# A change to a kernel

A Trainium2 kernel in raw Bass. Each change is traced through the code before it is run; then its result is given, and at the end why.

## The inputs

From the reference program:

~~~python
D_MODEL = 1024
BATCH = 1
SEQ = 256
DEPTH = 2
DEC_BATCH = 8
DEC_SEQ = 4
PAST_LEN = 2048
PAGE_SIZE = 128
D_MIX = D_MODEL
D_RET = D_MIX // 2
D_CONV = D_MIX - D_RET
N_RET_HEADS = 4
HEAD_DK = D_RET // N_RET_HEADS
HEAD_DV = D_RET // N_RET_HEADS
RET_CHUNK = 128
ROPE_BASE = 10000.0
CONV_WIDTH = 31
N_EXPERTS = 16
N_GROUPS = 4
EXPERTS_PER_GROUP = N_EXPERTS // N_GROUPS
TOP_K = 2
D_FF_EXPERT = D_MODEL
MOE_BLOCK = 128
N_MOD = 6
EPS = 1e-6
D_IN = 4 * D_RET + 2 * D_CONV
kernel_name = "hybrid_retention_conformer_grouped_moe_step"
_drawn_inputs = setup_inputs
def setup_inputs(seed: int = 0) -> dict:
    key = jax.random.key(seed)
    ks = jax.random.split(key, 24)
    L, D, E, F = DEPTH, D_MODEL, N_EXPERTS, D_FF_EXPERT
    def nrm(k, shape, s):
        return jax.random.normal(k, shape, jnp.float32) * s
    return {
        "x_prompt": nrm(ks[0], (BATCH, SEQ, D), 1.0),
        "x_sample": nrm(ks[1], (DEC_BATCH, DEC_SEQ, D), 1.0),
        "state_ret": nrm(ks[2], (L, DEC_BATCH, N_RET_HEADS, HEAD_DK, HEAD_DV), 0.5),
        "state_conv": nrm(ks[3], (L, DEC_BATCH, CONV_WIDTH - 1, D_CONV), 0.5),
        "c_prompt": nrm(ks[4], (BATCH, D), 1.0),
        "c_sample": nrm(ks[5], (DEC_BATCH, D), 1.0),
        "w_mod": nrm(ks[6], (L, D, N_MOD * D), 0.5 * D ** -0.5),
        "b_mod": nrm(ks[7], (L, N_MOD * D), 0.02),
        "g_mix_norm": 1.0 + nrm(ks[8], (L, D), 0.02),
        "w_in": nrm(ks[9], (L, D, D_IN), D ** -0.5),
        "w_conv": nrm(ks[10], (L, CONV_WIDTH, D_CONV), CONV_WIDTH ** -0.5),
        "b_conv": nrm(ks[11], (L, D_CONV), 0.02),
        "g_conv_ln": 1.0 + nrm(ks[12], (L, D_CONV), 0.02),
        "b_conv_ln": nrm(ks[13], (L, D_CONV), 0.02),
        "g_ret_gn": 1.0 + nrm(ks[14], (L, D_RET), 0.02),
        "w_out": nrm(ks[15], (L, D_MIX, D), D_MIX ** -0.5),
        "g_ffn_norm": 1.0 + nrm(ks[16], (L, D), 0.02),
        "w_router": nrm(ks[17], (D, E), D ** -0.5),
        "b_router": nrm(ks[18], (E,), 0.01),
        "w_exp_gate": nrm(ks[19], (L, E, D, F), D ** -0.5),
        "w_exp_up": nrm(ks[20], (L, E, D, F), D ** -0.5),
        "w_exp_down": nrm(ks[21], (L, E, F, D), F ** -0.5),
        "g_final": 1.0 + nrm(ks[22], (D,), 0.02),
    }
def setup_inputs(seed=0):
    import zlib
    import numpy as np
    out = dict(_drawn_inputs(seed))
    spreads = {}
    factors = {'g_conv_ln': 3.086,
     'b_conv_ln': 3.09,
     'g_ret_gn': 4.585,
     'g_final': 7.989,
     'b_router': 2.68}
    for name, (base, spread) in spreads.items():
        noise = np.random.default_rng([zlib.crc32(name.encode()), seed]).standard_normal(out[name].shape)
        drawn = base * np.exp(spread * noise) if base else spread * noise
        out[name] = __import__('jax').numpy.asarray(drawn.astype(out[name].dtype))
    for name, factor in factors.items():
        out[name] = (out[name] * factor).astype(out[name].dtype)
    return out
~~~

## The kernel

This version passes the check below. Parts that the changes do not touch are left out, as marked.

~~~python
import math
from contextlib import ExitStack
import numpy as np
import concourse.bass as bass
from concourse import mybir
L, D, SEQ, B, T_DEC = 2, 1024, 256, 8, 4
NS = B * T_DEC
T = SEQ + NS
P = 128
KC = D // P
TILES = [(0, P), (P, P), (2 * P, NS)]
H, DH = 4, 128
D_RET, D_CONV = 512, 512
CT = D_CONV // P
TAPS, HIST = 31, 30
PAST = 2048
E, GROUPS, EPG = 16, 4, 4
# ... lines 18 to 20 left out
NC = 1 + B
# ... lines 22 to 24 left out
UK = 2
UQ = KC // UK
FRING = HIST + SEQ
SRING = HIST + T_DEC
R_GMIX, R_GFFN, R_BMOD, R_BCONV, R_GCLN, R_BCLN, R_GRET, R_GFIN, NROWS = 0, 8, 16, 64, 68, 72, 76, 80, 88
M_SH1, M_SC1, M_GT1, M_SH2, M_SC2, M_GT2 = 0, 8, 16, 24, 32, 40
NMB = NMOD * KC
LG = [math.log(1.0 - 2.0 ** (-5.0 - h)) for h in range(H)]
CDEC_P = [math.exp(P * g) for g in LG]
CDEC_S = [math.exp(T_DEC * g) for g in LG]
CONST = [("ident", 128), ("tri", 128), ("ones", 128), ("fold", 2 * NC), ("decay", 4 * 128), ("sdecay", 4 * NS),
         ("cos", T), ("sin", T), ("qdec", 4 * (P + NS)), ("kdec", 12), ("smask", B), ("iota", 2 * BLK),
         ("ekey", E), ("gkey", GROUPS), ("valid", 3)]
COFF, _o = {}, 0
for _n, _w in CONST:
# ... lines 40 to 45 stand in the diff
    c["ident"] = np.eye(P)
    c["tri"] = (i[:, None] < i[None, :]).astype(float)
    c["ones"] = np.ones((P, P))
    fold = np.zeros((P, 2, NC))
    for r in range(P):
        if r % 32 < NC:
# ... lines 52 to 55 left out
    c["decay"] = np.stack([np.where(rel >= 0, np.exp(np.maximum(rel, 0) * g), 0.0) * scale for g in LG], 1).reshape(P, -1)
    s = np.arange(NS)
    srel = s[None, :] - s[:, None]
    same = (s[None, :] // T_DEC == s[:, None] // T_DEC) & (srel >= 0)
# ... lines 60 to 65 left out
    pos = np.concatenate([np.arange(SEQ), PAST + s % T_DEC]).astype(np.float32)
# ... lines 67 to 69 left out
    qi = np.concatenate([np.arange(P) + 1, s % T_DEC + 1])
    c["qdec"] = np.broadcast_to(np.stack([np.exp(qi * g) for g in LG]).reshape(1, -1), (P, 4 * (P + NS)))
    kd = np.zeros((P, 3, 4))
    for h, g in enumerate(LG):
        kd[:, 0, h] = kd[:, 1, h] = np.exp((P - 1 - i) * g) * scale
        kd[:NS, 2, h] = np.exp((T_DEC - 1 - s % T_DEC) * g) * scale
    c["kdec"] = kd.reshape(P, -1)
    sm = np.zeros((P, B))
    sm[s, s // T_DEC] = 1.0
# ... lines 79 to 86 left out
class Chain:
    def __init__(self, eng, sem):
        self.eng, self.sem, self.n = eng, sem, 0
    def link(self, ins):
        ins.then_inc(self.sem, 1)
        self.n += 1
        self.eng.wait_ge(self.sem, self.n)
def hybrid_step_kernel(nc, x_prompt, x_sample, state_ret, state_conv, c_prompt, c_sample, w_mod, b_mod, g_mix_norm,
# ... lines 95 to 100 left out
    with ctx:
# ... lines 102 to 104 left out
        xT = sb("xT", [P, KC, T])
        hT = sb("hT", [P, KC, T])
        big = sb("big", [P, KC, T])
        cst = sb("cst", [P, NCONST])
        vecT = sb("vecT", [P, L, NROWS])
        wcT = sb("wcT", [P, L, TAPS * CT])
        mod = sb("mod", [P, NMB, NC])
        wr = sb("wr", [P, KC, E])
        brow = sb("brow", [P, E])
        condT = sb("condT", [P, KC, 32])
        stat = sb("stat", [P, 2, T])
# ... lines 116 to 121 left out
        qm = sb("qm", [P, H, B * NS])
# ... lines 123 to 125 left out
        ps = ctx.enter_context(nc.psum_tensor("ps", [P, 8, 512], f32))
# ... lines 127 to 143 left out
        x_tok = cut("setup", 3, D)
        c_tok = cut("setup", D)
        c_sig = cut("setup", D)
        vrows = cut("setup", L, P)
        wcrows = cut("setup", L, P)
# ... lines 149 to 152 left out
        cT = cut("mix", CT, T)
# ... lines 154 to 161 left out
        vmask = cut("mix", D)
# ... lines 163 to 165 left out
        cbt = arena[:, used["mix"] - D - H * P - 1024:used["mix"] - D - H * P] \
            .rearrange("p (a b) -> p a b", a=2)
        cbt_start = used["mix"] - D - H * P - 1024
# ... lines 169 to 173 left out
        vc = proj[:, 8:12, 0:SEQ].rearrange("p h (c e) -> p h c e", c=2)
        head_mean, smp_mean = rt[:, 15, 0:3 * H].rearrange("p (a h) -> p a h", a=3), rt[:, 15, 3 * H:3 * H + 1]
        S_a = big[:, :, :].rearrange("p a b -> p (a b)")[:, 0:2 * B * DH]
# ... lines 177 to 182 left out
        h2tok = cut("moe", 3, D)
# ... lines 184 to 193 left out
        selw = cut("moe", 3, 2 * BLK)
        selw1 = cut("moe", 3, 2 * BLK)
        selT = cut("moe", T)
        assert used["moe"] <= cbt_start
# ... lines 198 to 213 stand in the diff
        tick = sem("tick")
        mix_over, layer_done = sem("mix_over"), sem("layer_done")
        mix_names = """h_scaled h2_scaled var_ready rstd_ready sh_ready hs_ready h_ready cb_trans cb_copied pad_ready
        inproj_done z_sig a_ready proj_copied conv_ready sconv_ready a_trans atok_copied atok_stored hist_stored rot_ready
# ... lines 218 to 227 left out
        S = {n: sem(n) for n in mix_names + moe_names}
# ... lines 229 to 233 left out
        V = type("Signals", (), S)
# ... lines 235 to 237 left out
        SETUP = [0 if s >= G_CONV * UQ else 1 for s in range(NSLOT)]
        PRE = [3 if s >= UQ else 2 for s in range(NSLOT)]
# ... lines 240 to 244 left out
        def _(sp):
            mod_v = w_mod.rearrange("l (q k p) c -> l q p k c", q=UQ, p=P)
            in_v = w_in.rearrange("l (q k p) c -> l q p k c", q=UQ, p=P)
            out_v = w_out.rearrange("l (q k p) c -> l q p k c", q=UQ, p=P)
            exp_v = [w.rearrange("l e (q k p) c -> (l e) q p k c", q=UQ, p=P) for w in (w_exp_gate, w_exp_up, w_exp_down)]
            for row, n, src in ((R_GMIX, 8, g_mix_norm), (R_GFFN, 8, g_ffn_norm), (R_BMOD, NMB, b_mod), (R_BCONV, 4, b_conv),
                                (R_GCLN, 4, g_conv_ln), (R_BCLN, 4, b_conv_ln), (R_GRET, 4, g_ret_gn)):
# ... lines 252 to 258 stand in the diff
                    sp.wait_ge(freed[s], 1)
                    sp.sem_inc(tick, 1)
                    sp.dma_start(ring[:, s], mod_v[0, q, :, :, (1 - j) * D:(2 - j) * D]).then_inc(loaded[s], 16)
            blk = sp.alloc_register("blocks_before")
            sp.reg_mov(blk, 0)
            def conv_load(layer, uses):
                for q in range(UQ):
                    s = G_CONV * UQ + q
                    sp.wait_ge(freed[s], uses(s))
                    sp.sem_inc(tick, 1)
                    sp.dma_start(ring[:, s], in_v[layer, q, :, :, 2 * D:3 * D]).then_inc(loaded[s], 16)
            conv_load(0, lambda s: 1)
            for l in range(L):
                b0 = sp.snap(blk)
                for j in (G_QK, G_VG):
                    for q in range(UQ):
                        s = j * UQ + q
                        sp.wait_ge(freed[s], unit_uses(s, l, 0, b0))
                        sp.sem_inc(tick, 1)
                        sp.dma_start(ring[:, s], in_v[l, q, :, :, j * D:(j + 1) * D]).then_inc(loaded[s], 16)
                def mod_load(group, k, layer, part):
                    for q in range(UQ):
                        s = group * UQ + q
                        sp.wait_ge(freed[s], unit_uses(s, l, k, b0))
                        sp.sem_inc(tick, 1)
                        sp.dma_start(ring[:, s], mod_v[layer, q, :, :, part * D:(part + 1) * D]).then_inc(loaded[s], 16)
# ... lines 285 to 287 left out
                for q in range(UQ):
                    s = 2 * UQ + q
                    sp.wait_ge(freed[s], unit_uses(s, l, 2, b0))
                    sp.sem_inc(tick, 1)
                    sp.dma_start(ring[:, s], out_v[l, q]).then_inc(loaded[s], 16)
                mod_load(1, 2, l, 5)
                with sp.Fori(0, E) as e:
                    b = sp.snap(blk)
                    for j in range(3):
                        for q in range(UQ):
                            s = j * UQ + q
                            sp.wait_ge(freed[s], unit_uses(s, l, PRE[s], b))
                            sp.sem_inc(tick, 1)
                            sp.dma_start(ring[:, s], exp_v[j][bass.ds(l * E + e, 1), q]
                                         .rearrange("a p k c -> (a p) k c")).then_inc(loaded[s], 16)
# ... lines 303 to 305 left out
                if l < L - 1:
                    b1 = sp.snap(blk)
                    for j in range(2):
                        for q in range(UQ):
                            s = j * UQ + q
                            sp.wait_ge(freed[s], unit_uses(s, l, PRE[s], b1))
                            sp.sem_inc(tick, 1)
                            sp.dma_start(ring[:, s], mod_v[l + 1, q, :, :, (1 - j) * D:(2 - j) * D]).then_inc(loaded[s], 16)
# ... lines 314 to 316 left out
            sp.dma_start(yp[:, :, 0:512], x_tok[:, 0:2, 0:512]).then_inc(y_out, 16)
            sp.wait_ge(fin_cd, 1)
            sp.dma_start(yp[:, 0, 512:D], x_tok[:, 0, 512:D]).then_inc(y_out, 16)
            sp.wait_ge(fin_cp, 4)
            sp.dma_start(yp[:, 1, 512:D], x_tok[:, 1, 512:D]).then_inc(y_out, 16)
            sp.wait_ge(fin_cd, 2)
            sp.dma_start(y_sample.rearrange("b t d -> (b t) d"), x_tok[0:NS, 2, :]).then_inc(y_out, 16)
            sp.wait_ge(y_out, 64)
        @block.tensor
        def _(pe):
            def mm(out, lhsT, rhs, start, stop):
                return nc.tensor.matmul(out, lhsT, rhs, start=start, stop=stop, skip_group_check=True)
            def tr(out, in_, n):
                return nc.tensor.transpose(out, in_, ident[0:n, 0:n])
            nn = pe.alloc_register("block_count")
# ... lines 332 to 364 stand in the diff
                    pe.wait_ge(loaded[s], loads(s))
                    for kk in range(UK):
                        for nh in range(2):
                            t = 32 * (kk * 2 + nh)
                            last = mm(ps[t:t + 32, bank, :], condT[:, q * UK + kk, :], ring[:, s, kk, nh * 512:nh * 512 + 512],
                                      q == 0, q == UQ - 1)
                    last.then_inc(freed[s], 1)
            def mod_folds(bank, c0, src):
                for m in range(4):
                    last = mm(ps[:, bank, c0 + m * 2 * NC:c0 + (m + 1) * 2 * NC], src[:, m * P:(m + 1) * P], C("fold"), True, True)
                return last
            def mod_turn(bank, src):
                for m in range(4):
                    last = tr(ps[:, bank, m * P:(m + 1) * P], src[:, m * P:(m + 1) * P], P)
                return last
# ... lines 380 to 388 stand in the diff
                pe.wait_ge(cb_loaded, l * 16 + 16)
                for ct in range(CT):
                    for r in range(2):
                        last = tr(ps[:, 4 + ct // 2, (ct % 2) * 240 + r * 120:(ct % 2) * 240 + r * 120 + 120],
                                  cbt[0:120, r, ct * P:(ct + 1) * P], 120)
                    last.then_inc(V.cb_trans, 1)
                n = 0
# ... lines 396 to 404 stand in the diff
                                pe.wait_ge(V.proj_copied, n - 4 - 8 + 1)
                            elif n % 2 == 0:
                                pe.wait_ge(V.a_ready, (n - 4) // 2 + 1)
                            else:
                                pe.wait_ge(V.z_sig, (n - 4) // 2 + 1)
                        for k in range(KC):
                            if n == 0:
# ... lines 412 to 417 stand in the diff
                                last.then_inc(freed[g * UQ + k // UK], 1)
                            if n in (8, 16) and k == 0:
                                last.then_inc(freed[(G_CONV if n == 8 else G_QK) * UQ + UQ - 1], 1)
                        last.then_inc(V.inproj_done, 1)
                        n += 1
                        if n == 20:
# ... lines 424 to 426 left out
                            feature_sum(6, cT, CT).then_inc(V.ln_sum, 1)
                        if n == 22:
                            pe.wait_ge(V.proj_copied, 12)
                            for t, bank in enumerate((7, 4, 5)):
                                t0, m = TILES[t]
                                for h in range(H):
                                    last = tr(ps[0:m, bank, h * P:(h + 1) * P], proj[:, 8 + h, t0:t0 + m], P)
                                last.then_inc(V.v_trans, 1)
                    if g == G_QK:
                        pe.wait_ge(V.a_ready, 4)
                        pe.wait_ge(V.cb_copied, 4)
                        for ct in range(CT):
                            tr(ps[0:HIST, 4, ct * P:(ct + 1) * P], fullv[:, ct, FRING - HIST:FRING], P)
                        for ct in range(CT):
                            last = tr(ps[0:NS, 5, ct * P:(ct + 1) * P], rtmp[:, ct, :], P)
# ... lines 442 to 445 left out
                for c in range(2):
                    for h in range(H):
                        last = mm(ps[:, 4 + c, h * P:(h + 1) * P], proj[:, 4 + h, c * P:(c + 1) * P], proj[:, h, c * P:(c + 1) * P],
                                  True, True)
                        if c == 0 and h == 0:
                            last.then_inc(freed[G_VG * UQ + UQ - 1], 1)
                    last.then_inc(V.score_done, 1)
                for h in range(H):
                    last = mm(ps[0:NS, 0, h * NS:(h + 1) * NS], proj[:, 4 + h, SEQ:T], proj[:, h, SEQ:T], True, True)
                last.then_inc(V.score_done, 1)
                pe.wait_ge(V.ln_centered, 1)
                mod_slab(6, 2, layer_load(1))
                pe.drain().then_inc(V.mod2_done, 1)
                pe.wait_ge(V.v_copied, 3)
                for t, bank in enumerate((2, 7, 0)):
                    if t == 2:
                        pe.wait_ge(V.sc_ready, 3)
                    t0, m = TILES[t]
# ... lines 464 to 472 left out
                feature_sum(1, lnsq, CT).then_inc(V.ln_var, 1)
# ... lines 474 to 531 left out
                for s in range(2 * UQ, 3 * UQ):
                    pe.wait_ge(loaded[s], layer_load(2)(s))
# ... lines 534 to 563 left out
                feature_sum(7, sq2, KC, arrived=V.norm2_sq).then_inc(V.norm2_sum, 1)
# ... lines 565 to 627 left out
                with pe.Fori(0, E) as e:
                    nsub = pe.value_load(nsubi[0:1, bass.ds(e, 1)], min_val=1, max_val=MAXSUB)
                    with pe.Fori(0, nsub):
                        pe.reg_add(nn, nn, 1)
                        def unit(s):
                            pe.wait_ge(loaded[s], l * (16 * LOADS[s]) + e * 16 + 16 * (SETUP[s] + PRE[s] + 1))
# ... lines 634 to 674 left out
                        for k in range(KC):
# ... lines 676 to 679 left out
                            if k % UK == UK - 1 and k < KC - 1:
# ... lines 681 to 687 left out
                if l < L - 1:
                    mod_slab(2, 0, layer_load(PRE[0] + E))
                    pe.drain().then_inc(mod_done, 1)
                pe.wait_ge(V.x_end, 4)
                combine(3).then_inc(V.last_comb, 1)
                if l < L - 1:
                    pe.wait_ge(mod_evac, 2 * l + 3)
                    mod_turn(2, gs).then_inc(fold_done, 1)
                for i, c in enumerate(CHUNKS):
                    pe.wait_ge(V.next_sq, i + 1)
                    last = mm(ps[:, 6, 0:T], ones, big[:, c, :], i == 0, i == KC - 1)
                last.then_inc(x_summed, 1)
                if l < L - 1:
                    mod_slab(3, 1, layer_load(PRE[UQ] + E))
                    pe.drain().then_inc(mod_done, 1)
                    pe.wait_ge(mod_evac, 2 * l + 4)
                    mod_turn(3, hs).then_inc(fold_done, 1)
                pe.sem_inc(layer_done, 1)
            pe.wait_ge(mix_open, L + 1)
            n = 0
            for hf in range(2):
                for k in range(4):
                    pe.wait_ge(fin_y, 4 * hf + k + 1)
                for t, (t0, m) in enumerate(TILES):
                    for k in range(4):
                        last = tr(ps[0:m, n, k * P:(k + 1) * P], hT[:, hf * 4 + k, t0:t0 + m], P)
# ... lines 714 to 716 left out
        def _(act):
            def a(out, in_, f=ACT.Copy, **kw):
                return nc.scalar.activation(out, in_, f, **kw)
            def shifted(sh, scaled, done):
                for k in range(KC):
                    act.wait_ge(scaled, k + 1)
                    a(hT[:, k, 0:SEQ], hT[:, k, 0:SEQ], ACT.Identity, bias=mod[:, sh + k, 0:1]).then_inc(done, 1)
            def root(buf):
# ... lines 725 to 745 stand in the diff
            for l in range(L):
                act.wait_ge(mix_open, l + 1)
                vec = vecT[:, l, :]
                act.wait_ge(V.var_ready, 1)
                root(stat[:, 1, :])
# ... lines 751 to 753 left out
                for ct in range(CT):
# ... lines 755 to 758 left out
                for i in range(4):
# ... lines 760 to 762 left out
                    a(zsig[:, i % 2, :], ps[:, (2 * i + 1) % 4, 0:T], ACT.Sigmoid).then_inc(V.z_sig, 1)
                for n in range(16):
                    act.wait_ge(V.inproj_done, 8 + n + 1)
                    a(proj[:, n, :], ps[:, n % 4, 0:T]).then_inc(V.proj_copied, 1)
                    if n == 13:
                        for t, bank in enumerate((7, 4, 5)):
                            m = TILES[t][1]
# ... lines 770 to 780 left out
                a(lnsq, cT, ACT.Square).then_inc(V.ln_sq, 1)
                act.wait_ge(V.proj_copied, 16)
                a(gsig, proj[:, 12:16, :], ACT.Sigmoid).then_inc(V.g_sig, 1)
                act.wait_ge(V.st_done, 1)
                act.wait_ge(V.cb_trans, CT)
                a(s1, ps[:, 3, :]).then_inc(V.s1_copied, 1)
                def square_head(h):
                    act.wait_ge(V.o_done, h + 1)
                    a(gn_sq[:, h, :], ps[:, HEAD_BANK[h], 0:T], ACT.Square).then_inc(V.gn_sq, 1)
# ... lines 790 to 812 left out
                for k in range(KC):
                    act.wait_ge(V.x_mid, k + 1)
                    a(sq2[:, k, :], xT[:, k, :], ACT.Square).then_inc(V.norm2_sq, 1)
# ... lines 816 to 837 left out
                with act.Fori(0, nb) as n:
                    act.wait_ge(V.gate_done, n + 1)
                    act.sem_inc(freed[UQ - 1], 1)
                    a(gs, ps[:, 2, :], ACT.Sigmoid).then_inc(V.sig_done, 1)
# ... lines 842 to 846 left out
                    act.sem_inc(freed[3 * UQ - 1], 1)
                    a(ysb, ps[:, 0, :]).then_inc(V.y_copied, 1)
                act.wait_ge(mix_open, l + 2)
                def evac_next(j):
                    act.wait_ge(mod_done, 2 * l + 3 + j)
                    a((gs, hs)[j], ps[:, 2 + j, :]).then_inc(mod_evac, 1)
                for i, c in enumerate(CHUNKS):
                    act.wait_ge(V.x_end, i + 1)
                    a(big[:, c, :], xT[:, c, :], ACT.Square).then_inc(V.next_sq, 1)
                    if i == 5 and l < L - 1:
                        evac_next(0)
                if l < L - 1:
                    evac_next(1)
                act.sem_inc(layer_done, 1)
            act.wait_ge(mix_open, L + 1)
            act.wait_ge(fin_rs, 2)
            a(stat[:, 1, :], stat[:, 1, :], ACT.Sqrt).then_inc(fin_rs, 1)
            for n, (hf, t) in enumerate(((0, 0), (0, 1), (0, 2), (1, 1))):
                m = TILES[t][1]
                act.wait_ge(fin_tr, 3 * hf + t + 1)
                a(x_tok[0:m, t, hf * 512:hf * 512 + 512], ps[0:m, 3 * hf + t, :]).then_inc(fin_cp, 1)
        @block.vector
        def _(dve):
            v = nc.vector
            def bc(ap2, n):
                return ap2.unsqueeze(1).to_broadcast([ap2.shape[0], n, ap2.shape[1]])
# ... lines 873 to 886 stand in the diff
                v.reciprocal(dst, dst).then_inc(V.var_ready, 1)
            def modulated(ch, bank, sh, sca, nth, scaled):
                smp = hT[:, :, SEQ:T].rearrange("p k (b t) -> p k b t", b=B)
                xs = xT[:, :, SEQ:T].rearrange("p k (b t) -> p k b t", b=B)
                v.tensor_tensor(smp, xs, mod[:, sca:sca + KC, 1:NC].unsqueeze(3).to_broadcast([P, KC, B, T_DEC]), ALU.mult)
                inverse_var(ch, stat[:, 1, :], ps[:, bank, 0:T], D)
                dve.wait_ge(V.rstd_ready, nth)
                ch.link(v.tensor_tensor(hT[:, :, SEQ:T], hT[:, :, SEQ:T], bc(stat[:, 1, SEQ:T], KC), ALU.mult))
                v.tensor_tensor(smp, smp, mod[:, sh:sh + KC, 1:NC].unsqueeze(3).to_broadcast([P, KC, B, T_DEC]), ALU.add)
                for k in range(KC):
                    v.scalar_tensor_tensor(hT[:, k, 0:SEQ], xT[:, k, 0:SEQ], mod[:, sca + k, 0:1], stat[:, 1, 0:SEQ],
                                           ALU.mult, ALU.mult).then_inc(scaled, 1)
            def add_gated(ch, bank_of, gt, arrived, done, blocks):
                for m in blocks:
                    dve.wait_ge(arrived, m + 1)
                    src = ps[:, bank_of(m), :]
                    v.tensor_tensor(rtmp[:, m, :].rearrange("p (b t) -> p b t", b=B), src[:, SEQ:T].rearrange("p (b t) -> p b t", b=B),
                                    bl(mod[:, gt + m, 1:NC], T_DEC), ALU.mult).then_inc(V.dchain, 1)
                    ch.n += 1
                    v.scalar_tensor_tensor(xT[:, m, 0:SEQ], src[:, 0:SEQ], mod[:, gt + m, 0:1], xT[:, m, 0:SEQ],
                                           ALU.mult, ALU.add)
                    dve.wait_ge(V.dchain, ch.n)
                    v.tensor_tensor(xT[:, m, SEQ:T], xT[:, m, SEQ:T], rtmp[:, m, :], ALU.add).then_inc(done, 1)
            for l in range(L):
# ... lines 911 to 913 left out
                vec, wc = vecT[:, l, :], wcT[:, l, :]
                def add_mod_bias(fold, j):
                    o = mod[:, j * KC:(j + 1) * KC, :].rearrange("p (n m) c -> p n m c", n=2)
                    bm = vec[:, R_BMOD + j * KC:R_BMOD + (j + 1) * KC].rearrange("p (n m) -> p n m", n=2)
                    src = fold.rearrange("p (m n c) -> p n m c", m=4, n=2)
                    return v.tensor_tensor(o, src, bm.unsqueeze(3).to_broadcast([P, 2, 4, NC]), ALU.add)
                def turned(bank, kk):
                    return ps[:, bank, :].rearrange("p (m k n c) -> p m k n c", m=4, k=2, n=2)[:, :, kk, :, 0:NC]
                def add_turned(bank, j):
                    o = mod[:, j * KC:(j + 1) * KC, :].rearrange("p (n m) c -> p m n c", n=2)
                    bm = vec[:, R_BMOD + j * KC:R_BMOD + (j + 1) * KC].rearrange("p (n m) -> p m n", n=2)
                    ch.link(v.tensor_tensor(o, turned(bank, 0), bm.unsqueeze(3).to_broadcast([P, 4, 2, NC]), ALU.add))
                    return v.tensor_tensor(o, turned(bank, 1), o, ALU.add)
# ... lines 927 to 940 stand in the diff
                    if k == 2:
                        dve.wait_ge(fold_done, 2 * l + 2)
                        add_turned(3, 0).then_inc(V.sh_ready, 1)
                        dve.wait_ge(V.sh_ready, 1)
                        v.tensor_tensor(smp, smp, mod[:, M_SH1:M_SH1 + KC, 1:NC].unsqueeze(3).to_broadcast([P, KC, B, T_DEC]), ALU.add) \
                            .then_inc(V.hs_ready, 1)
# ... lines 947 to 952 stand in the diff
                    dve.wait_ge(V.inproj_done, 2 * i + 1)
                    v.tensor_tensor(fullv[:, i, HIST:FRING], src[:, 0:SEQ], zsig[:, i % 2, 0:SEQ], ALU.mult)
                    v.tensor_tensor(rtmp[:, i, :], src[:, SEQ:T], zsig[:, i % 2, SEQ:T], ALU.mult)
                    v.tensor_tensor(fullv[:, i, FRING:].rearrange("p (b w) -> p b w", b=B)[:, :, HIST:],
                                    src[:, SEQ:T].rearrange("p (b t) -> p b t", b=B),
                                    zsig[:, i % 2, SEQ:T].rearrange("p (b t) -> p b t", b=B), ALU.mult).then_inc(V.a_ready, 1)
                    dve.wait_ge(V.a_ready, i + 1)
                tap_done = [0] * CT
                def conv_tap(ct, tap):
                    wcol = wc[:, tap * CT + ct:tap * CT + ct + 1]
                    src = fullv[:, ct, tap:tap + SEQ]
                    if tap == 0:
                        ins = v.tensor_scalar(cT[:, ct, 0:SEQ], src, wcol, vec[:, R_BCONV + ct:R_BCONV + ct + 1], ALU.mult, ALU.add)
                    else:
                        dve.wait_ge(V.dchain, tap_done[ct])
                        ins = v.scalar_tensor_tensor(cT[:, ct, 0:SEQ], src, wcol, cT[:, ct, 0:SEQ], ALU.mult, ALU.add)
# ... lines 969 to 981 left out
                rest = [[(ct, tap) for tap in range(start, TAPS)] for ct, start in ((0, 21), (1, 16), (2, 8), (3, 0))]
                for n in range(TAPS):
# ... lines 984 to 1009 left out
                v.tensor_tensor(cT, cT, bc(stat[:, 0, :], CT), ALU.subtract).then_inc(V.ln_centered, 1)
# ... lines 1011 to 1018 left out
                for c in range(2):
                    dve.wait_ge(V.score_done, c + 1)
                    v.tensor_tensor(sc[:, c, :], ps[:, 4 + c, :], C("decay"), ALU.mult).then_inc(V.sc_ready, 1)
# ... lines 1022 to 1059 left out
                v.tensor_tensor(cT, cT, bc(stat[:, 1, :], CT), ALU.mult).then_inc(V.ln_scaled, 1)
# ... lines 1061 to 1071 left out
                for j in range(2):
                    add_mod_bias(ps[:, 6, j * 128:j * 128 + KC * NC], 2 + j).then_inc(V.mod2_added, 1)
# ... lines 1074 to 1102 left out
                dve.wait_ge(in_wr, 32)
# ... lines 1104 to 1197 left out
                with dve.Fori(0, nb) as n:
# ... lines 1199 to 1222 left out
                    dve.sem_inc(freed[2 * UQ - 1], 1)
# ... lines 1224 to 1231 left out
                xs = xT[:, :, SEQ:T].rearrange("p k (b t) -> p k b t", b=B)
                ech.link(v.tensor_tensor(racc, racc, mod[:, M_GT2:M_GT2 + KC, 1:NC].unsqueeze(3).to_broadcast([P, KC, B, T_DEC]), ALU.mult))
                ech.link(v.tensor_tensor(xs, xs, racc, ALU.add))
                for i, c in enumerate(CHUNKS):
                    dve.wait_ge(V.last_comb, i // 2 + 1)
                    src = ps[:, PAIR_BANKS[i // 2][i % 2], :]
                    v.tensor_tensor(rtmp[:, c, :].rearrange("p (b t) -> p b t", b=B), src[:, SEQ:T].rearrange("p (b t) -> p b t", b=B),
                                    bl(mod[:, M_GT2 + c, 1:NC], T_DEC), ALU.mult).then_inc(V.echain, 1)
                    ech.n += 1
                    v.scalar_tensor_tensor(xT[:, c, 0:SEQ], src[:, 0:SEQ], mod[:, M_GT2 + c, 0:1], xT[:, c, 0:SEQ], ALU.mult, ALU.add)
                    dve.wait_ge(V.echain, ech.n)
                    v.tensor_tensor(xT[:, c, SEQ:T], xT[:, c, SEQ:T], rtmp[:, c, :], ALU.add).then_inc(V.x_end, 1)
                dve.sem_inc(layer_done, 1)
            dve.wait_ge(mix_open, L + 1)
            dve.wait_ge(x_summed, L + 1)
            v.tensor_scalar(stat[:, 1, :], ps[:, 6, 0:T], 1.0 / D, EPS, ALU.mult, ALU.add).then_inc(fin_rs, 1)
            dve.wait_ge(fin_rs, 1)
            v.reciprocal(stat[:, 1, :], stat[:, 1, :]).then_inc(fin_rs, 1)
            dve.wait_ge(fin_rs, 3)
            for k in range(KC):
                v.scalar_tensor_tensor(hT[:, k, :], xT[:, k, :], vecT[:, 0, R_GFIN + k:R_GFIN + k + 1], stat[:, 1, :],
                                       ALU.mult, ALU.mult).then_inc(fin_y, 1)
            for t in (0, 2):
                m = TILES[t][1]
                dve.wait_ge(fin_tr, 3 + t + 1)
                v.tensor_copy(x_tok[0:m, t, 512:D], ps[0:m, 3 + t, :]).then_inc(fin_cd, 1)
        @block.gpsimd
# ... lines 1259 to 1264 stand in the diff
            pool.wait_ge(rows_copied, 2)
# ... lines 1266 to 1271 stand in the diff
                rets_v = ret_s.rearrange("l b h d e -> l h d b e")
                def state(h):
                    return S_h[h].rearrange("p (b e) -> p b e", b=B)
                def dstate(v5, h):
# ... lines 1276 to 1278 left out
                pool.wait_ge(V.cb_copied, CT)
                pool.wait_ge(V.a_ready, CT)
                pc = Chain(pool, V.pchain)
                win = fullv[:, :, FRING:].rearrange("p c (b w) -> p c b w", b=B)
                slot = cprod.rearrange("p (k c s) -> p k c s", k=8, c=CT)
                flat = cprod.rearrange("p (k w) -> p k w", k=8)
                csum = cpsum.rearrange("p (c s) -> p c s", c=CT)
                for rnd in range(4):
                    for k in range(8):
                        tap = rnd * 8 + k
                        if tap < TAPS:
                            last = gp.tensor_tensor(slot[:, k].rearrange("p c (b t) -> p c b t", b=B), win[:, :, :, tap:tap + T_DEC],
                                                    wc[:, tap * CT:(tap + 1) * CT].unsqueeze(2).unsqueeze(3)
                                                    .to_broadcast([P, CT, B, T_DEC]), ALU.mult)
                        else:
                            last = gp.tensor_copy(slot[:, k], vec[:, R_BCONV:R_BCONV + CT].unsqueeze(2).to_broadcast([P, CT, NS]))
# ... lines 1295 to 1302 left out
                gp.tensor_tensor(cT[:, :, SEQ:T], csum, slot[:, 0], ALU.add).then_inc(V.sconv_ready, 1)
                pool.wait_ge(V.atok_copied, 2)
                pool.dma_start(conv_p[l, 0], atok[0:HIST, 0, :]).then_inc(V.atok_stored, 16)
                for b in range(B):
                    pool.dma_start(conv_s[l, b, HIST - T_DEC:HIST, :],
                                   atok[b * T_DEC:(b + 1) * T_DEC, 1, :]).then_inc(V.hist_stored, 16)
# ... lines 1309 to 1319 left out
                for i, h in enumerate(STATE_ORDER):
                    if i >= 2:
                        pool.wait_ge(V.snew_done, i - 1)
                    gp.tensor_tensor(vmasks[i % 2][0:NS, :].rearrange("p (b e) -> p b e", b=B),
                                     vt[0:NS, 2, h * P:(h + 1) * P].unsqueeze(1).to_broadcast([NS, B, DH]),
                                     C("smask")[0:NS].unsqueeze(2).to_broadcast([NS, B, DH]), ALU.mult).then_inc(V.vmask_ready, 1)
# ... lines 1326 to 1360 left out
~~~

## The check

Each version is built for the chip and then run in the instruction-level simulator with its race detector on. The run must end, and the outputs must be finite and agree with the reference within bounds. A version can fail by a data race, a semaphore race, a deadlock, NaN or inf, wrong values, a read of memory that it has not written, or a refusal by the build. The simulator fills memory that was never written with NaN and refuses most reads of bytes that still belong to an earlier tile.

## Change 1, to the kernel above

~~~diff
--- before.py
+++ after.py
@@ -40,6 +40,7 @@
     COFF[_n] = (_o, _w)
     _o += _w
 NCONST = _o
+NFIRST = COFF["decay"][0]
 def constants():
     c = {}
     i = np.arange(P)
@@ -198,16 +199,18 @@
         HEAD_BANK, VAR_BANK, OUT_BANK = (4, 5, 2, 0), (7, 3, 1, 3), (7, 6, 4, 5)
         STATE_BANKS = ((0, 1), (2, 3))
         STATE_ORDER = (2, 3, 0, 1)
+        X_BANK = (4, 5, 7, 3)
         PAIR_BANKS = ((6, 7), (0, 5), (1, 4), (0, 5))
         CHUNKS = [c for j in range(4) for c in (j, 4 + j)]
         def sem(name):
             return ctx.enter_context(nc.semaphore(name))
         loaded = [sem(f"unit_loaded{s}") for s in range(NSLOT)]
         freed = [sem(f"unit_freed{s}") for s in range(NSLOT)]
-        in_const, in_x, in_c, in_rows, in_wr = (sem(n) for n in ("in_const", "in_x", "in_c", "in_rows", "in_wr"))
-        (cpad, c_sigd, c_act, c_trans, cond_ready, x_trans, x_copied, rows_trans, rows_copied, mod_done, mod_evac,
+        in_first, in_const, in_x, in_c, in_rows, in_taps, in_wr = (sem(n) for n in (
+            "in_first", "in_const", "in_x", "in_c", "in_rows", "in_taps", "in_wr"))
+        (cpad, cond_step, x_trans, x_copied, x_squared, rows_trans, rows_copied, mod_done, mod_evac,
          fold_done) = (sem(n) for n in (
-             "cpad", "c_sigd", "c_act", "c_trans", "cond_ready", "x_trans", "x_copied", "rows_trans", "rows_copied",
+             "cpad", "cond_step", "x_trans", "x_copied", "x_squared", "rows_trans", "rows_copied",
              "mod_done", "mod_evac", "fold_done"))
         mix_open, moe_open, y_out, fin_cp = (sem(n) for n in ("mix_open", "moe_open", "y_out", "fin_cp"))
         cb_loaded, routed, x_summed = sem("cb_loaded"), sem("routed"), sem("x_summed")
@@ -252,7 +255,6 @@
                 sp.dma_start(vrows[row:row + n, :, :], src.rearrange("l (r p) -> r l p", p=P)).then_inc(in_rows, 16)
             for l in range(L):
                 sp.dma_start(vrows[R_GFIN:R_GFIN + 8, l, :], g_final.rearrange("(r p) -> r p", p=P)).then_inc(in_rows, 16)
-            sp.dma_start(wcrows[0:TAPS * CT, :, :], w_conv.rearrange("l t (c p) -> (t c) l p", p=P)).then_inc(in_rows, 16)
             for j in range(2):
                 for q in range(UQ):
                     s = j * UQ + q
@@ -332,33 +334,31 @@
             taken = pe.alloc_register("chunks_taken")
             for s in range(NSLOT):
                 pe.sem_inc(freed[s], 1)
-            pe.wait_ge(in_const, 16)
-            pe.wait_ge(c_act, 1)
-            for k in range(KC):
-                last = tr(ps[:, 2, k * 16:k * 16 + NC], c_tok[0:NC, k * P:(k + 1) * P], NC)
-            last.then_inc(c_trans, 1)
-            pe.wait_ge(in_rows, 16 * 10)
-            for l in range(L):
-                tr(ps[:, 0, l * P:l * P + NROWS], vrows[0:NROWS, l, :], NROWS)
-                last = tr(ps[:, 1, l * P:l * P + TAPS * CT], wcrows[0:TAPS * CT, l, :], TAPS * CT)
-            last.then_inc(rows_trans, 1)
-            pe.wait_ge(in_x, 48)
-            for k in range(KC):
-                if k >= 2:
-                    pe.wait_ge(x_copied, k - 1)
-                for t0, n in TILES:
-                    last = tr(ps[:, 6 + k % 2, t0:t0 + n], x_tok[0:n, t0 // P, k * P:(k + 1) * P], n)
-                last.then_inc(x_trans, 1)
             def feature_sum(bank, src, n, width=T, arrived=None):
                 for k in range(n):
                     if arrived:
                         pe.wait_ge(arrived, k + 1)
                     last = mm(ps[:, bank, 0:width], ones, src[:, k, :], k == 0, k == n - 1)
                 return last
-            pe.wait_ge(x_copied, KC + 1)
-            feature_sum(6, big, KC).then_inc(x_summed, 1)
-            pe.wait_ge(cond_ready, 1)
-            pe.wait_ge(rows_copied, 2)
+            pe.wait_ge(in_first, 16)
+            pe.wait_ge(cond_step, 2)
+            for k in range(KC):
+                last = tr(ps[:, 2, k * 16:k * 16 + NC], c_tok[0:NC, k * P:(k + 1) * P], NC)
+            last.then_inc(cond_step, 1)
+            pe.wait_ge(in_x, 48)
+            for k in range(KC):
+                if k >= 4:
+                    pe.wait_ge(x_copied, k - 3)
+                for t0, n in TILES:
+                    last = tr(ps[:, X_BANK[k % 4], t0:t0 + n], x_tok[0:n, t0 // P, k * P:(k + 1) * P], n)
+                last.then_inc(x_trans, 1)
+            pe.wait_ge(in_rows, 16 * 9)
+            for l in range(L):
+                last = tr(ps[:, 0, l * P:l * P + NROWS], vrows[0:NROWS, l, :], NROWS)
+            last.then_inc(rows_trans, 1)
+            feature_sum(6, big, KC, arrived=x_squared).then_inc(x_summed, 1)
+            pe.wait_ge(cond_step, 4)
+            pe.wait_ge(rows_copied, 1)
             def mod_slab(bank, j, loads):
                 for q in range(UQ):
                     s = j * UQ + q
@@ -380,9 +380,14 @@
             for j in range(2):
                 mod_slab(j, j, lambda s: 16)
                 pe.drain().then_inc(mod_done, 1)
+                if j == 0:
+                    pe.wait_ge(in_taps, 16)
+                    pe.wait_ge(x_copied, KC)
+                    for l in range(L):
+                        last = tr(ps[:, 7, l * P:l * P + TAPS * CT], wcrows[0:TAPS * CT, l, :], TAPS * CT)
+                    last.then_inc(rows_trans, 1)
                 pe.wait_ge(mod_evac, j + 1)
                 mod_turn(2 + j, modS[:, j, :]).then_inc(fold_done, 1)
-            pe.wait_ge(x_copied, KC)
             pe.wait_ge(in_wr, 32)
             for l in range(L):
                 pe.wait_ge(mix_open, l + 1)
@@ -396,9 +401,6 @@
                 def layer_load(k):
                     return lambda s: l * (16 * LOADS[s]) + 16 * (SETUP[s] + k + 1)
                 for g, cols in ((G_CONV, [0, 4, 1, 5, 2, 6, 3, 7]), (G_QK, range(8)), (G_VG, range(8))):
-                    for q in range(UQ):
-                        s = g * UQ + q
-                        pe.wait_ge(loaded[s], layer_load(0)(s))
                     for m in cols:
                         if n >= 4:
                             if n - 4 >= 8:
@@ -412,6 +414,9 @@
                                 if k == 0:
                                     pe.wait_ge(V.hs_ready, 1)
                                 pe.wait_ge(V.h_ready, k + 1)
+                            if m == cols[0] and k % UK == 0:
+                                s = g * UQ + k // UK
+                                pe.wait_ge(loaded[s], layer_load(0)(s))
                             last = mm(ps[:, n % 4, 0:T], ring[:, g * UQ + k // UK, k % UK, m * P:(m + 1) * P], hT[:, k, :],
                                       k == 0, k == KC - 1)
                             if m == cols[-1] and k % UK == UK - 1 and k < KC - 1:
@@ -725,21 +730,18 @@
                 a(buf, buf, ACT.Sqrt).then_inc(V.rstd_ready, 1)
             act.dma_start(c_tok[0:1, :], c_prompt).then_inc(in_c, 16)
             act.dma_start(c_tok[1:NC, :], c_sample).then_inc(in_c, 16)
-            act.dma_start(cst[:, :], consts).then_inc(in_const, 16)
+            act.dma_start(cst[:, 0:NFIRST], consts[:, 0:NFIRST]).then_inc(in_first, 16)
             act.dma_start(x_tok[:, 0:2, :], x_prompt[0].rearrange("(r p) d -> p r d", p=P)).then_inc(in_x, 16)
             act.dma_start(x_tok[0:NS, 2, :], x_sample.rearrange("b t d -> (b t) d")).then_inc(in_x, 32)
-            act.dma_start(wr[:, :, :], w_router.rearrange("(k p) e -> p k e", p=P)).then_inc(in_wr, 16)
-            act.dma_start(brow[:, :], b_router.partition_broadcast(P)).then_inc(in_wr, 16)
+            act.dma_start(cst[:, NFIRST:], consts[:, NFIRST:]).then_inc(in_const, 16)
             act.wait_ge(in_c, 32)
-            a(c_sig[0:NC, :], c_tok[0:NC, :], ACT.Sigmoid).then_inc(c_sigd, 1)
-            act.wait_ge(c_trans, 1)
+            a(c_sig[0:NC, :], c_tok[0:NC, :], ACT.Sigmoid).then_inc(cond_step, 1)
+            act.wait_ge(cond_step, 3)
             act.wait_ge(cpad, 1)
-            a(condT[:, :, 0:NC], ps[:, 2, 0:KC * 16].rearrange("p (k c) -> p k c", k=KC)[:, :, 0:NC]).then_inc(cond_ready, 1)
+            a(condT[:, :, 0:NC], ps[:, 2, 0:KC * 16].rearrange("p (k c) -> p k c", k=KC)[:, :, 0:NC]).then_inc(cond_step, 1)
             for k in range(0, KC):
-                act.wait_ge(x_trans, k + 1)
-                a(xT[:, k, :], ps[:, 6 + k % 2, 0:T]).then_inc(x_copied, 1)
-            act.wait_ge(x_copied, KC)
-            a(big[:, :, :], xT[:, :, :], ACT.Square).then_inc(x_copied, 1)
+                act.wait_ge(x_copied, k + 1)
+                a(big[:, k, :], xT[:, k, :], ACT.Square).then_inc(x_squared, 1)
             for j in range(2):
                 act.wait_ge(mod_done, j + 1)
                 a(modS[:, j, :], ps[:, j, :]).then_inc(mod_evac, 1)
@@ -873,14 +875,15 @@
             def bl(ap2, n):
                 return ap2.unsqueeze(2).to_broadcast([ap2.shape[0], ap2.shape[1], n])
             v.memset(condT[:, :, :], 0.0).then_inc(cpad, 1)
-            v.memset(qm[:, :, :], 0.0)
-            dve.wait_ge(c_sigd, 1)
-            v.tensor_tensor(c_tok[0:NC, :], c_tok[0:NC, :], c_sig[0:NC, :], ALU.mult).then_inc(c_act, 1)
+            dve.wait_ge(cond_step, 1)
+            v.tensor_tensor(c_tok[0:NC, :], c_tok[0:NC, :], c_sig[0:NC, :], ALU.mult).then_inc(cond_step, 1)
+            for k in range(KC):
+                dve.wait_ge(x_trans, k + 1)
+                v.tensor_copy(xT[:, k, :], ps[:, X_BANK[k % 4], 0:T]).then_inc(x_copied, 1)
             dve.wait_ge(rows_trans, 1)
             v.tensor_copy(vecT[:, :, :], ps[:, 0, 0:L * P].rearrange("p (l r) -> p l r", l=L)[:, :, 0:NROWS]).then_inc(rows_copied, 1)
-            v.tensor_copy(wcT[:, :, :], ps[:, 1, 0:L * P].rearrange("p (l r) -> p l r", l=L)[:, :, 0:TAPS * CT]).then_inc(rows_copied, 1)
-            dve.wait_ge(rows_copied, 2)
-            dve.wait_ge(in_const, 16)
+            v.memset(qm[:, :, :], 0.0)
+            dve.wait_ge(rows_copied, 1)
             dve.wait_ge(x_copied, KC)
             def inverse_var(ch, dst, src, n):
                 ch.link(v.tensor_scalar(dst, src, 1.0 / n, EPS, ALU.mult, ALU.add))
@@ -927,14 +930,18 @@
                 def scale_to_gain(sca, gain):
                     return v.scalar_tensor_tensor(mod[:, sca:sca + KC, :], mod[:, sca:sca + KC, :], 1.0,
                                                   bl(vec[:, gain:gain + KC], NC), ALU.add, ALU.mult)
+                if l == 0:
+                    dve.wait_ge(x_summed, 1)
+                    inverse_var(ch, stat[:, 1, :], ps[:, 6, 0:T], D)
                 dve.wait_ge(fold_done, 2 * l + 1)
                 ch.link(add_turned(2, 1))
                 ch.link(scale_to_gain(M_SC1, R_GMIX))
                 smp = hT[:, :, SEQ:T].rearrange("p k (b t) -> p k b t", b=B)
-                v.tensor_tensor(smp, xT[:, :, SEQ:T].rearrange("p k (b t) -> p k b t", b=B),
-                                mod[:, M_SC1:M_SC1 + KC, 1:NC].unsqueeze(3).to_broadcast([P, KC, B, T_DEC]), ALU.mult)
-                dve.wait_ge(x_summed, l + 1)
-                inverse_var(ch, stat[:, 1, :], ps[:, 6, 0:T], D)
+                ch.link(v.tensor_tensor(smp, xT[:, :, SEQ:T].rearrange("p k (b t) -> p k b t", b=B),
+                                        mod[:, M_SC1:M_SC1 + KC, 1:NC].unsqueeze(3).to_broadcast([P, KC, B, T_DEC]), ALU.mult))
+                if l > 0:
+                    dve.wait_ge(x_summed, l + 1)
+                    inverse_var(ch, stat[:, 1, :], ps[:, 6, 0:T], D)
                 dve.wait_ge(V.rstd_ready, 1)
                 ch.link(v.tensor_tensor(hT[:, :, SEQ:T], hT[:, :, SEQ:T], bc(stat[:, 1, SEQ:T], KC), ALU.mult))
                 for k in range(KC):
@@ -947,6 +954,11 @@
                     v.scalar_tensor_tensor(hT[:, k, 0:SEQ], xT[:, k, 0:SEQ], mod[:, M_SC1 + k, 0:1], stat[:, 1, 0:SEQ],
                                            ALU.mult, ALU.mult).then_inc(V.h_scaled, 1)
                 v.memset(fullv[:, :, 0:HIST], 0.0).then_inc(V.pad_ready, 1)
+                if l == 0:
+                    dve.wait_ge(in_const, 16)
+                    dve.wait_ge(rows_trans, 2)
+                    v.tensor_copy(wcT[:, :, :], ps[:, 7, 0:L * P].rearrange("p (l r) -> p l r", l=L)[:, :, 0:TAPS * CT]).then_inc(rows_copied, 1)
+                    dve.wait_ge(rows_copied, 2)
                 def gate_in(i):
                     dve.wait_ge(V.z_sig, i + 1)
                     src = ps[:, (2 * i) % 4, :]
@@ -1259,6 +1271,9 @@
         def _(pool):
             gp = nc.gpsimd
             hist_v = state_conv.rearrange("l b t c -> l (b t) c").rearrange("l (r p) c -> l p r c", p=120)
+            pool.dma_start(wcrows[0:TAPS * CT, :, :], w_conv.rearrange("l t (c p) -> (t c) l p", p=P)).then_inc(in_taps, 16)
+            pool.dma_start(wr[:, :, :], w_router.rearrange("(k p) e -> p k e", p=P)).then_inc(in_wr, 16)
+            pool.dma_start(brow[:, :], b_router.partition_broadcast(P)).then_inc(in_wr, 16)
             pool.dma_start(cbt[0:120, :, :], hist_v[0]).then_inc(cb_loaded, 16)
             pool.sem_inc(mix_open, 1)
             pool.sem_inc(moe_open, 1)
@@ -1266,6 +1281,7 @@
             for l in range(L):
                 vec, wc = vecT[:, l, :], wcT[:, l, :]
                 pool.wait_ge(x_summed, l + 1)
+                pool.wait_ge(V.hs_ready, 1)
                 pool.dma_start(conv_s[l, :, 0:HIST - T_DEC, :].rearrange("b t c -> b (t c)"),
                                state_conv[l, :, T_DEC:HIST, :].rearrange("b t c -> b (t c)")).then_inc(V.hist_stored, 16)
                 ret_v = state_ret.rearrange("l b h d e -> l h d b e")
~~~

### Trace

1. Hunks in order.
- `NFIRST = COFF["decay"][0]`: 128+128+128+2*9 = 402.
- Semaphores: `X_BANK = (4, 5, 7, 3)`; adds `in_first`, `in_taps`, `cond_step`, `x_squared`; drops four condition semaphores.
- SP: loses the `w_conv` load.
- PE setup: reordered; x goes to banks 4, 5, 7, 3, rows to bank 0, sums to bank 6.
- PE mod loop: tap transposes to bank 7 between slab 0 and its turn.
- PE projection: ring waits move into the k loop.
- ACT: constants split in two DMAs; x copies leave for DVE; squares go per chunk.
- DVE setup: x copies, late `qm` memset, `vecT` only.
- DVE layer: variance earlier at l=0; `smp` multiply linked; `wcT` copied after the pad memset.
- Pool: issues taps, `wr` and `brow`; adds a wait on `V.hs_ready`.

2. `cond_step` has two incrementing engines and PE besides. Can a wait be met by the wrong increment? ACT's sigmoid makes 1; DVE waits 1 and its multiply makes 2; PE waits 2 and its last transpose makes 3; ACT waits 3 and its copy makes 4; PE waits 4. Each increment follows a wait on the one before, so each value has one author. Bank 2 is read by the copy before 4, and `mod_turn(2, ...)` comes after `pe.wait_ge(cond_step, 4)`.

3. Counts. Rows: seven sources plus L = 2 loads of `g_final` give 9, and PE waits `16 * 9` = 144. x: 16+32 = 48, still awaited as 48. `in_wr` gets 16+16 and is awaited as 32 by PE and DVE. `in_taps` has one DMA, awaited as 16. Semaphores: four dropped, four added, so no growth.

4. Constants. Does anything read beyond column 402 before `in_const`? PE's setup uses ident and ones, inside the first part. DVE waits `in_const` at l=0 ahead of `gate_in`, and the printed uses ("decay") come later. Pool's `C("smask")` follows `pool.wait_ge(rows_copied, 2)`, whose second increment DVE issues after that wait. ACT's and PE's later work past n=4 depends on `V.a_ready` from DVE, also after it. The two DMAs write disjoint columns. Every printed reader is covered.

5. x transposes by hand. k=0..3 fill banks 4, 5, 7, 3 with no wait; none had an earlier tenant. k=4 waits `x_copied` 1, so bank 4 has been read; k=7 waits 4, so bank 3 has. DVE waits `x_trans` k+1 and copies to `xT[:, k, :]`, and ACT waits `x_copied` k+1 and squares into `big[:, k, :]`. `feature_sum(6, big, KC, arrived=x_squared)` waits k+1 before each matmul. DVE's earlier wait needs only `cond_step` 1 from ACT, so no circle forms. All 8 chunks are copied before DVE reads `xT` in the layer (`dve.wait_ge(x_copied, KC)`).

6. Bank 0: rows transposed, copied to `vecT`, then PE waits `rows_copied` 1 before slab 0 writes it. The old wait on 2 also guarded bank 1, but taps no longer pass through bank 1. Bank 3's `mod_turn` at j=1 comes after `pe.wait_ge(x_copied, KC)`, now at j=0, which also covers the cb transposes into 4 and 5 at l=0.

7. Bank 7 holds the taps until DVE's late `wcT` copy. Can PE overwrite it first? Printed writers: cb transposes use 4 and 5, projections `n % 4`, and the next bank 7 write is at n=22 behind `pe.wait_ge(V.proj_copied, 12)`. By then PE at n=4 and on has waited on `V.a_ready`, which DVE issues in `gate_in` after the copy and after `dve.wait_ge(rows_copied, 2)`. So the read precedes the write.

8. Arena reuse is the sharper question: `wcrows` is a setup cut and may lie under mix buffers, while `v.memset(fullv[:, :, 0:HIST], 0.0)` now precedes `dve.wait_ge(rows_trans, 2)`. The overlap itself is in omitted lines. However, DVE has already waited `fold_done` 1 and, at k=2, `fold_done` 2. Those ride on turns issued after the tap transposes, and the Trainium skill's TensorE page says matmuls start and complete in program order. The taps are read by then. Pool waits `rows_copied` 2. ACT's copies of cb wait on PE transposes after all setup.

9. Deadlock around the late taps. PE at j=0 waits `in_taps`: Pool issues that DMA before its own `rows_copied` 2 wait, as it does `mix_open`. DVE needs `fold_done`, then `rows_trans` 2, which PE has already issued by then. Pool's first layer waits for `rows_copied` 2 then `hs_ready`; DVE reaches both without Pool. PE's first projection needs `h_ready` and `hs_ready`, which DVE and ACT give without a PE wait. At l=1 `hs_ready` depends on `fold_done` 4 and `x_summed` 2, both issued by PE before layer 1. The clearing of V is in omitted lines; Pool's new wait only delays its history DMA.

10. Variance order at l=0. `inverse_var` reads bank 6 after `x_summed` 1, and ACT roots `stat` after `var_ready`, with two `mod_evac` copies ahead of it. Those need only `mod_done`, which does not need the variance. The `smp` write formerly gained its order from the links in `inverse_var`; now `ch.link(v.tensor_tensor(smp, ...))` waits for it before the `hT` multiply. At l=1 the link stands too, with the variance after it. The DVE read-after-write hazard is closed.

11. Ring waits. At `m == cols[0]`, k = 0, 2, 4, 6 gives slots g*4 + 0, 1, 2, 3, each before its first matmul; k=1, 3, 5, 7 reuse them, and later m reads the same four. Fewer waits stand before n=8, k=0, which frees the conv group's last slot, so SP cannot be newly blocked.

12. `qm` memset carries no increment; later linked DVE work follows it in the queue, and `rows_copied` 1 belongs to the copy before it. Its readers sit well past many DVE signals such as `a_ready`. Pool DMAs into `wr`, `brow` and `wcrows` carry no transpose, so the Pool queue may issue them.

13. Weighing: no fault was followed to an end. The riskiest new access is the tap data, in `wcrows` and bank 7, held past the pad memset; `fold_done`, issued after the tap transposes, and `V.a_ready` close it. The forecast is that the version passes, with the omitted clears and arena cuts as the remaining doubt.

Verdict before the run: it passes the check (chance of passing: 86 in 100).

### Result

The version passed the check. It also gave the right result on a Trainium2 chip.

## Why change 1 passed

A near version failed with a data race:

~~~text
RaceCondition: Single-core race (core 0)
READ(hT) without proper synchronization with prior op WRITE(hT) which is DVE instruction #18, but this READ is only synchronized with DVE instructions through #17.
Prior Instruction I-2963 : DVE TensorTensor wait:S[dchain]>=4 out=[dt.float32@hT_set+256:[[2304, 128], [288, 8], [1, 32]]] in=[dt.float32@xT_set+256:[[2304, 128], [288, 8], [1, 32]], dt.float32@mod_set+73:[[432, 128], [9, 8], [1, 8], [0, 4]]] op=AluOpType.mult 
[cut]
~~~

From that version to this one:

~~~diff
--- before.py
+++ after.py
@@ -938,6 +938,6 @@
                 ch.link(scale_to_gain(M_SC1, R_GMIX))
                 smp = hT[:, :, SEQ:T].rearrange("p k (b t) -> p k b t", b=B)
-                v.tensor_tensor(smp, xT[:, :, SEQ:T].rearrange("p k (b t) -> p k b t", b=B),
-                                mod[:, M_SC1:M_SC1 + KC, 1:NC].unsqueeze(3).to_broadcast([P, KC, B, T_DEC]), ALU.mult)
+                ch.link(v.tensor_tensor(smp, xT[:, :, SEQ:T].rearrange("p k (b t) -> p k b t", b=B),
+                                        mod[:, M_SC1:M_SC1 + KC, 1:NC].unsqueeze(3).to_broadcast([P, KC, B, T_DEC]), ALU.mult))
                 if l > 0:
                     dve.wait_ge(x_summed, l + 1)
~~~

The easiest place to break is the sample part of `hT` at l=0. The old code wrote `smp` unlinked. The linked `tensor_scalar` of `inverse_var` followed it on DVE, so its `dchain` wait covered the write before the `hT` multiply. This change moves that variance ahead of `fold_done` at l=0, so without a new link nothing linked stands between `smp` and the `hT` multiply. `ch.link(v.tensor_tensor(smp, ...))` now makes DVE wait for the write itself. At l=1 the variance still follows.

The near version lacked only that link. The message names the write: a DVE TensorTensor multiply of `xT` and `mod` into `hT`, issued at `dchain` 4. The count fits: one link in `inverse_var`, two around `add_turned`, one for `scale_to_gain`. The reader is cut from the message; likely it is the next `hT` multiply, covered only through DVE instruction #17 while the write is #18. `V.rstd_ready` does not help, because ACT's root follows the earlier variance, not `smp`.

The rule comes from the message, and the Trainium skill's VectorE page agrees: queue order and the DRAIN do not make a same-engine read-after-write safe. The near version on a chip: not run.

The trace in hindsight. The forecast was right. Step 10 decided it: it found the order that `inverse_var` used to give and the link that replaces it.

Step 9 has three false phrases. "DVE reaches both without Pool": `rows_copied` 2 rests on `in_taps`, and ACT's root behind `hs_ready` on `mix_open`, both from Pool; no circle forms because Pool issues both before its first wait. "which DVE and ACT give without a PE wait": DVE waits `fold_done` 1 and 2 and `x_summed` 1, all from PE; no circle forms because PE issues them before its first projection. "only delays its history DMA": the wait stands at the head of Pool's layer loop, so all Pool work of that layer that follows it is delayed as well.

Step 8's arena overlap and the clears in step 9 rested on left-out lines. The result settles that neither fails in this version.

To carry over. When a linked instruction is moved earlier on VectorE, list the unlinked writes before it whose completion its wait used to cover, and check that a wait or an explicit drain still covers each before the next read.
